# A change to a kernel

A Trainium2 kernel in Tile. Each change is traced through the code before it is run; then its result is given, and at the end why.

## The inputs

From the reference program:

~~~python
D_MODEL = 1024
BATCH = 1
SEQ = 512
DEPTH = 1
GRID_W = 64
D_MIX = 256
N_BRANCH = 4
EPS = 1e-6
HY_ORDER = 2
HY_SHORT = 3
HY_BANDS = 16
HY_EMB = 2 * HY_BANDS + 1
HY_FFN = 64
HY_TARGET = 1e-2
HY_FAST_DECAY = 0.3
HY_SLOW_DECAY = 1.5
FN_GROUPS = 4
MLA_HEADS = 4
MLA_NOPE = 64
MLA_ROPE = 32
MLA_V = 64
MLA_Q_RANK = 256
MLA_KV_RANK = 128
ROPE_THETA = 10000.0
Q_BLOCK = 128
NA_HEADS = 4
NA_HEAD_DIM = D_MIX // NA_HEADS
NA_WIN_R = 8
NA_WIN_C = 16
N_EXPERTS = 16
EC_CAPACITY_FACTOR = 2
D_FF_EXPERT = 1024
PLE_DIM = 256
HY_COLS = 3 * D_MIX
FN_COLS = D_MIX
NA_COLS = 3 * D_MIX
GATE_COLS = N_BRANCH * D_MODEL
IN_SIZES = (HY_COLS, FN_COLS, MLA_Q_RANK, MLA_KV_RANK, MLA_ROPE, NA_COLS, GATE_COLS)
IN_COLS = sum(IN_SIZES)
kernel_name = "hybrid_hyena_fnet_mla_natten_ec_moe_encoder"
~~~

The reference program's inputs, by name, type and shape:

~~~text
x: float32 [1, 512, 1024]
p: float32 [1, 1, 512, 256]
norm1_g: float32 [1, 1024]
w_in: float32 [1, 1024, 6304]
b_gate: float32 [1, 4096]
hy_conv_w: float32 [1, 3, 768]
hy_conv_b: float32 [1, 768]
hf_w1: float32 [1, 33, 64]
hf_b1: float32 [1, 64]
hf_freq: float32 [1, 2, 64]
hf_w2: float32 [1, 64, 64]
hf_b2: float32 [1, 64]
hf_w3: float32 [1, 64, 1024]
hy_skip: float32 [1, 2, 256]
q_norm_g: float32 [1, 256]
w_uq: float32 [1, 256, 384]
kv_norm_g: float32 [1, 128]
w_ukv: float32 [1, 128, 512]
rpb: float32 [1, 4, 15, 31]
w_br: float32 [1, 4, 256, 1024]
w_out: float32 [1, 1024, 1024]
norm2_g: float32 [1, 1024]
w_router: float32 [1, 1024, 16]
w_e_gate: float32 [1, 16, 1024, 1024]
w_e_up: float32 [1, 16, 1024, 1024]
w_e_down: float32 [1, 16, 1024, 1024]
norm3_g: float32 [1, 1024]
w_ple_gate: float32 [1, 1024, 1024]
w_ple_proj: float32 [1, 256, 1024]
final_g: float32 [1024]
~~~

## The kernel

This version passes the check below. Parts that the changes do not touch are left out, as marked.

~~~python
import math
from contextlib import ExitStack, contextmanager, nullcontext
import numpy as np
import concourse.bass as bass
from concourse import mybir
F32 = mybir.dt.float32
F32R = mybir.dt.float32r
I32 = mybir.dt.int32
U32 = mybir.dt.uint32
AF = mybir.ActivationFunctionType
ALU = mybir.AluOpType
AX = mybir.AxisListType
PSUM = bass.MemoryType.PSUM
DRAM = bass.MemoryType.DRAM
D = 1024
T = 512
R, C = 8, 64
EPS = 1e-6
NEG = -1.0e30
TWO_PI_1 = 6.28125
TWO_PI_2 = float(np.float32(2 * math.pi - 6.28125))
TWO_PI_3 = float(np.float32(2 * math.pi - 6.28125 - float(np.float32(2 * math.pi - 6.28125))))
MAGIC = 12582912.0
PI_CLAMP = 3.1415925
TP = np.arange(T)
NAT = (TP % R) * C + TP // R
PAR = np.array([r * C + 2 * c2 + par for par in range(2) for c2 in range(32) for r in range(8)])
BIG = 14
HEAP = 26
MB = 11
NP = 14
LP = 100
FN = (2, 4)
XW = (1, 5, 7)
PW = (3,)
KS = 4
WARM = 4
SOLO = (14, 15)
NEARLY = 8
SM = {}
def _smalls_layout():
    off = 0
    for name, n in (("g1", 8), ("bg", 32), ("cw0", 6), ("cw1", 6), ("cw2", 6), ("cb", 6), ("sk", 4), ("qg", 2),
                    ("kg", 1), ("g3", 8), ("g2", 8), ("fr0", 1), ("fr1", 1), ("fb1", 1), ("fb2", 1)):
        SM[name] = (off, n)
        off += n
    return off
NSM = _smalls_layout()
def shape_constants():
    f = np.arange(256)
    c = {}
    tok = PAR.reshape(4, 128)
    ang = 2 * np.pi * (f[None, None, :] + 0.5) * tok[:, :, None] / 1024.0
    c["c_ht"] = np.concatenate([np.cos(ang), np.sin(ang)], axis=2)
    fi = f.reshape(2, 128)
    ai = 2 * np.pi * (fi[:, :, None] + 0.5) * PAR[None, None, :] / 1024.0
    c["c_hi"] = np.stack([np.cos(ai), np.sin(ai)], axis=2) / 512.0
    fo = np.array([r * C + cc for cc in range(C) for r in range(4)])
    af = 2 * np.pi * ((fo[None, None, :] * tok[:, :, None]) % 512) / 512.0
    c["c_ft"] = np.concatenate([np.cos(af), np.sin(af)], axis=2)
    a64 = 2 * np.pi * np.outer(np.arange(64), np.arange(64)) / 64.0
    sc = 1.0 / math.sqrt(512 * 64)
    cc64 = np.zeros((128, 256))
    for g in range(2):
        s = slice(64 * g, 64 * g + 64)
        cc64[s, 64 * g:64 * g + 64] = np.cos(a64) * sc
        cc64[s, 128 + 64 * g:128 + 64 * g + 64] = -np.sin(a64) * sc
    c["c_c64"] = cc64
    f32 = np.float32
    inv = (f32(10000.0) ** (-np.arange(0, 32, 2, dtype=f32) / f32(32))).astype(f32)
    ra = (np.arange(T, dtype=f32)[:, None] * inv).astype(f32)[NAT].T.astype(np.float64)
    co = np.concatenate([np.cos(ra), np.cos(ra)])
    si = np.concatenate([-np.sin(ra), np.sin(ra)])
    c["c_rope"] = np.stack([np.tile(co, (4, 1)), np.tile(si, (4, 1))], axis=1)
    t01 = np.linspace(0.0, 1.0, T, dtype=f32)
    bands = np.linspace(1e-4, 15, 16, dtype=f32)
    za = ((f32(2.0 * math.pi) * np.arange(T, dtype=f32))[:, None] * bands).astype(f32) / f32(T)
    z = np.concatenate([t01[:, None], np.cos(za.astype(np.float64)), -np.sin(za.astype(np.float64))], axis=1)
    c["c_z"] = z[PAR].T
    mx, mn = math.log(1e-2) / 0.3, math.log(1e-2) / 1.5
    dl = np.abs(np.linspace(mn, mx, 256, dtype=f32))
    win = np.exp(-(t01[:, None] * dl).astype(np.float64))
# ... lines 83 to 93 left out
        masks.append(np.repeat(np.where(ok, 0.0, NEG), 8, axis=1))
# ... lines 95 to 97 left out
    c["c_nat"] = np.tile(NAT[None, :], (128, 1))
    return {k: np.ascontiguousarray(v, dtype=np.float32) for k, v in c.items()}
def layouts(inp):
# ... lines 101 to 129 left out
    o["w_out"] = a["w_out"][0].reshape(4, 2, 128, 2, 512).transpose(3, 0, 2, 1, 4).reshape(8, 128, 1024)
    sm = np.zeros((128, NSM), np.float32)
    def put(name, v):
        off, n = SM[name]
        v = np.asarray(v).reshape(n, -1).T
        sm[:v.shape[0], off:off + n] = v
    put("g1", a["norm1_g"][0])
    put("bg", a["b_gate"][0])
# ... lines 138 to 142 left out
    put("kg", a["kv_norm_g"][0])
    put("g3", a["norm3_g"][0])
    put("g2", a["norm2_g"][0])
    put("fr0", a["hf_freq"][0, 0])
    put("fr1", a["hf_freq"][0, 1])
    put("fb1", a["hf_b1"][0])
    put("fb2", a["hf_b2"][0])
    o["sm"] = sm
    o["hf_w1"] = a["hf_w1"][0]
    o["hf_w2"] = a["hf_w2"][0]
# ... lines 153 to 157 left out
    gate, up = (a[k][0].reshape(16, 8, 128, 1024) for k in ("w_e_gate", "w_e_up"))
    o["w_gu"] = np.concatenate([gate, up], axis=3)
    o["w_dn"] = a["w_e_down"][0].reshape(16, 4, 2, 128, 1024).transpose(0, 1, 3, 2, 4).reshape(16, 4, 128, 2048)
    o["w_ple_gate"] = a["w_ple_gate"][0].reshape(8, 128, 1024)
    o["w_ple_proj"] = a["w_ple_proj"][0].reshape(2, 128, 1024)
    o["pT"] = a["p"][0, 0][NAT].T.reshape(2, 128, T).transpose(1, 0, 2)
# ... lines 164 to 166 left out
def in_order(tc, nc, mark, engine):
    last, on = None, False
    for i in list(nc.cur_bb.bb.instructions):
        if on and i.engine == engine:
            if last is not None:
                tc.add_manual_dep(i, last.name, mybir.DependencyInfo(
                    mybir.DependencyClass.NoSync, mybir.DependencyReason.DATA), reason="in order")
            last = i
        on = on or i is mark
def body(tc, nc, A, out):
    with ExitStack() as ctx:
        _body(ctx, tc, nc, A, out)
def _body(ctx, tc, nc, A, out):
    act, dve, pool, pe, sp = nc.scalar, nc.vector, nc.gpsimd, nc.tensor, nc.sync
    p0 = ctx.enter_context(tc.tile_pool(name="p0", bufs=1))
    dram = ctx.enter_context(tc.tile_pool(name="dram", bufs=1, space=DRAM))
    psum = ctx.enter_context(tc.tile_pool(name="psum", bufs=1, space=PSUM))
    NBANK = {"mm": 2, "pj": 1, "y": 1, "b": 2, "t": 2}
    def ps(tag):
        return psum.tile([128, 512], F32, name=f"ps_{tag}", tag=tag, bufs=NBANK[tag])
    sm = p0.tile([128, NSM], F32, name="sm")
    act.dma_start(sm, A["sm"])
    ident = p0.tile([128, 128], F32, name="ident")
    ones = p0.tile([128, 1], F32, name="ones")
    dve.memset(ones, 1.0)
    rfil = p0.tile([128, 4], F32, name="rfil")
    tiny = ctx.enter_context(tc.tile_pool(name="tiny", bufs=1))
    rbs = p0.tile([128, 512], F32, name="rbs")
    def S(name, i=0):
        o, n = SM[name]
        return sm[:, o + i:o + i + 1]
    act.activation(rfil[:, 0:1], ones, AF.Sin, scale=ones)
    dve.memset(rbs, 0.0)
    warm = ps("y")
    for i in range(WARM):
        pe.matmul(warm, rbs[:, 0:128], rbs, start=True, stop=True)
    hbg = p0.tile([128, 32], F32, name="hbg")
    dve.tensor_scalar(hbg, sm[:, SM["bg"][0]:SM["bg"][0] + 32], 0.5, None, op0=ALU.mult)
    def small(n, tag, dt=F32, bufs=8):
        return tiny.tile([128, 16], dt, name=tag, tag=tag, bufs=bufs)[:, :n]
    def rows(ap, b):
        return bass.AP(tensor=ap.tensor, offset=ap.offset + b * 16 * D, ap=[[D, 16], [C * D, 8], [1, D]])
    def rstd(v, scale, out=None, tag="r"):
        n = v.shape[1]
        ve = small(n, tag + "v", bufs=2)
        dve.tensor_scalar(ve, v, scale, EPS, op0=ALU.mult, op1=ALU.add)
        i = small(n, tag + "i", I32, bufs=2)
        dve.tensor_scalar(i, ve.bitcast(I32), 1, None, op0=ALU.arith_shift_right)
        dve.tensor_scalar(i, i, -1.0, 1597463007.0, op0=ALU.mult, op1=ALU.add)
        if n == 1:
            dve.tensor_scalar(ve, ve, -0.5, None, op0=ALU.mult)
        y = i.bitcast(F32)
        t = small(n, tag + "t", bufs=2)
        for it in range(3):
            if n == 1:
                dve.scalar_tensor_tensor(t, y, ve, y, op0=ALU.mult, op1=ALU.mult)
            else:
                dve.tensor_mul(t, y, y)
                dve.scalar_tensor_tensor(t, t, -0.5, ve, op0=ALU.mult, op1=ALU.mult)
            y2 = y if it < 2 else out if out is not None else small(n, tag + "o", bufs=2)
            dve.scalar_tensor_tensor(y2, t, 1.5, y, op0=ALU.add, op1=ALU.mult)
            y = y2
        return y
    def row_bcast(r, tag="b"):
        p = ps(tag)
        for b in range(4):
            pe.matmul(p[:, b * 128:(b + 1) * 128], r[:, b:b + 1].to_broadcast([128, 128]), ident,
                      start=True, stop=True)
        return p
    ring = ctx.enter_context(tc.tile_pool(name="ring", bufs=3))
    mpool = ctx.enter_context(tc.tile_pool(name="mp", bufs=1))
    def MT(name, dt=F32):
        return mpool.tile([128, 512], dt, name=name, tag="m", bufs=MB)
    def YT(name, dt=F32R):
        return mpool.tile([128, 512], dt, name=name, tag="y", bufs=8)
    ctxL = ctx.enter_context(ExitStack())
    ctxR = ctx.enter_context(ExitStack())
    hpool = ctxL.enter_context(tc.tile_pool(name="hT", bufs=1))
    wsp = ctxL.enter_context(tc.tile_pool(name="wsplit", bufs=2))
    gp = ctxL.enter_context(tc.tile_pool(name="gp", bufs=1))
    rb = ctxL.enter_context(tc.tile_pool(name="rb", bufs=4))
    ctxB = ctxR.enter_context(ExitStack())
    pin = ctxB.enter_context(tc.tile_pool(name="pin", bufs=8, side="right"))
    heap = ctxB.enter_context(tc.tile_pool(name="heap", bufs=HEAP, side="right"))
    def H(name, dt=F32):
        return heap.tile([128, 512], dt, name=name, tag="h")
    def PIN(name):
        return pin.tile([128, 512], F32, name=name, tag="p")
    def U_():
        return gp.tile([128, 528], F32, name="U", tag="U", bufs=2)
    wq = {}
    spare = []
    def room():
        if not spare:
            t = ring.tile([128, 2048], F32, name="w", tag="w")
            spare.extend([t[:, 0:1024], t[:, 1024:2048]])
        return spare.pop(0)
    def wload(key, src):
        t = room()
        sp.dma_start(t, src)
        wq[key] = t
    def wsplit(key):
        raw = wq.pop(key)
        hi = wsp.tile([128, 1024], F32R, name="whi", tag="whi")
        act.copy(hi, raw)
        lo = wsp.tile([128, 1024], F32R, name="wlo", tag="wlo")
        (pool if key in PW else dve).tensor_sub(lo, raw, hi.bitcast(F32))
        return hi, lo
    def split(name, v, alloc=H, eng=dve):
        n, w = v.shape
        hi = (YT if name == "ht" else alloc)(name + "h", F32R)[0:n, 0:w]
        lo = (YT if name == "P" else MT if name == "M" else alloc)(name + "l", F32R)[0:n, 0:w]
        act.copy(hi, v)
        eng.tensor_sub(lo, v, hi.bitcast(F32))
        return hi, lo
    def mms(p, w, ws, m, ms, start, stop):
        mm3(p, w[0][:, ws], w[1][:, ws], m[0][:, ms], m[1][:, ms], start, stop)
# ... lines 284 to 289 left out
    hhi = [hpool.tile([128, 512], F32R, name=f"hhi{k}") for k in range(8)]
    hlo = [hpool.tile([128, 512], F32R, name=f"hlo{k}") for k in range(8)]
    xt_ = []
    for k in range(8):
        t = PIN("xk")
        sp.dma_start(t, A["xT"][:, k])
        if k in XW:
            wload(XW.index(k), A["w_in"][XW.index(k)])
        xt_.append(t)
    w01 = []
    for k in range(8):
        act.activation(hhi[k], xt_[k], AF.Copy, scale=S("g1", k))
        dve.scalar_tensor_tensor(hlo[k], xt_[k], S("g1", k), hhi[k].bitcast(F32), op0=ALU.mult, op1=ALU.subtract)
        if k == 1:
            w01.append(wsplit(0))
# ... lines 305 to 307 left out
    for k in range(8):
        s2 = H("sq")
        act.activation(s2, xt_[k], AF.Square)
        if sq is None:
            sq = s2
        else:
            dve.tensor_add(sq, sq, s2)
    w3 = [H("w3a"), H("w3b")]
    for o in range(2):
        sp.dma_start(w3[o][0:64], A["hf_w3"][:, o * 512:(o + 1) * 512])
    win = []
    for i in range(4):
        t = YT("win", F32)
        sp.dma_start(t, A["c_win"][:, i])
        win.append(t)
    ht = []
    for i in range(4):
        t = H("ht")
        sp.dma_start(t, A["c_ht"][i])
        ht.append(t)
    for m in range(3, 6):
# ... lines 329 to 333 left out
    def sin_layer(p, fr, fb):
        a = H("sa")[0:64]
        dve.tensor_scalar(a, p, S(fb)[0:64], S(fr)[0:64], op0=ALU.add, op1=ALU.mult)
        k = H("sk")[0:64]
        dve.tensor_scalar(k, a, 1.0 / (2 * math.pi), MAGIC, op0=ALU.mult, op1=ALU.add)
        dve.tensor_scalar(k, k, MAGIC, None, op0=ALU.subtract)
        for c in (TWO_PI_1, TWO_PI_2, TWO_PI_3):
            dve.scalar_tensor_tensor(a, k, -c, a, op0=ALU.mult, op1=ALU.add)
        dve.tensor_scalar(a, a, PI_CLAMP, -PI_CLAMP, op0=ALU.min, op1=ALU.max)
        act.activation(a, a, AF.Sin)
        return a
    def mm3(p, whi, wlo, mhi, mlo, start, stop):
        pe.matmul(p, whi, mhi, start=start, stop=False)
        pe.matmul(p, whi, mlo, start=False, stop=False)
        pe.matmul(p, wlo, mhi, start=False, stop=stop)
    def proj(whi, wlo, tag="mm"):
        p = ps(tag)
        for k in range(8):
            s = slice(k * 128, (k + 1) * 128)
            mm3(p, whi[:, s], wlo[:, s], hhi[k], hlo[k], k == 0, k == 7)
        return p
    def proj_in(m, dst, view=None):
        p = proj(*(w01[m] if m < 3 else wsplit(m)), "pj" if m == 2 else "mm")
        if view is None:
            dve.tensor_mul(dst, p, rbs)
        else:
            dve.tensor_mul(view(dst), p.rearrange("p (c a r) -> p a c r", a=2, r=8),
                           rbs.rearrange("p (c a r) -> p a c r", a=2, r=8))
    UC = []
    for m in range(6):
        U = U_()
# ... lines 365 to 369 left out
        t1 = H("c1")
        act.activation(t1, U[:, 8:520], AF.Identity, bias=S("cb", m), scale=S("cw1", m))
        dve.scalar_tensor_tensor(t1, U[:, 0:512], S("cw0", m), t1, op0=ALU.mult, op1=ALU.add)
        uc = H("uc")
# ... lines 374 to 383 left out
        if m == FN[1]:
            p = ps("b")
            pe.matmul(p[0:64], w1[0:64, 64:128], h1, start=True, stop=True)
            h2 = split("h2", sin_layer(p[0:64], "fr1", "fb2"))
            w3 = [split("w3", w3[o][0:64]) for o in range(2)]
    ht = [split("ht", t) for t in ht]
    Pt, Mt = [], []
    prs = ps("t")
    for i in range(4):
        fb = []
        for o in range(2):
            p = ps("b")
            mms(p, h2, slice(i * 128, (i + 1) * 128), w3[o], slice(0, 512), True, True)
            f = H("fb")
            dve.tensor_mul(f, p, win[i])
            fb.append(f)
        P_, M_, Q_ = H("P"), H("M"), H("Q")
# ... lines 401 to 408 left out
        Qs = Q_
        Pt.append(split("P", P_, eng=dve))
        Mt.append(split("M", M_, eng=dve))
    for j in range(4):
        pe.matmul(prs[:, j:j + 1], Qs[:, j * 128:(j + 1) * 128], ones, start=True, stop=True)
    rstd(prs[:, 0:4], 1.0, out=rfil)
    KR, KI = [], []
    for fc in range(2):
        fs = slice(fc * 128, (fc + 1) * 128)
        fi = slice(256 + fc * 128, 256 + (fc + 1) * 128)
        for src, sl, dst in ((Pt, fs, KR), (Mt, fi, KI)):
            pr = []
            for par in (1, 0):
# ... lines 422 to 424 left out
                if par:
                    od = H("od")
                    act.copy(od, p)
            kk = [MT("K0"), MT("K1")]
            dve.tensor_add(kk[0], p, od)
            dve.tensor_sub(kk[1], p, od)
            dst.append(kk)
    hi_t = []
    for fc in range(2):
        r = []
        for tab in range(2):
            t = H("hi")
            sp.dma_start(t, A["c_hi"][fc, :, tab])
            r.append(t)
        hi_t.append(r)
    def long_conv(z, o):
# ... lines 441 to 483 left out
        for c in range(2):
# ... lines 485 to 493 left out
            t = H("cv")
            act.activation(t, p, AF.Identity, bias=0.0, scale=rfil[:, o * 2 + c:o * 2 + c + 1])
            dve.scalar_tensor_tensor(t, z[c], S("sk", o * 2 + c), t, op0=ALU.mult, op1=ALU.add)
            res.append(t)
        return res
    Y = {}
    @contextmanager
    def later(n):
        c = tc.cur_priority
        tc.cur_priority = c + n
        yield
        if n:
            tc.cur_priority = c
    def put_y(n, c, t):
        hi = YT("yh")
        act.copy(hi, t)
        lo = YT("yl")
        dve.tensor_sub(lo, t, hi.bitcast(F32))
        Y[n, c] = hi, lo
    z = UC[4:6]
    cv = long_conv(z, 0)
# ... lines 515 to 526 left out
    M = [MT(f"M{d}") for d in range(8)]
    first = [True] * 8
    def gates(n):
        wbr = []
        for d in range(8):
            wload(("g", n, d), A["w_in"][18 + n * 8 + d])
            t = rb.tile([128, 256], F32, name="wb", tag="wb")
            sp.dma_start(t, A["w_br"][n * 8 + d])
            wbr.append(t)
        for d in range(8):
            bh = rb.tile([128, 256], F32R, name="bh", tag="bh", bufs=2)
            act.copy(bh, wbr[d])
            bl = rb.tile([128, 256], F32R, name="bl", tag="bl", bufs=2)
            dve.tensor_sub(bl, wbr[d], bh.bitcast(F32))
            p = proj(*wsplit(("g", n, d)))
            g = gp.tile([128, 512], F32, name="sg", tag="sg", bufs=3)
            dve.tensor_mul(g, p, rbs)
            act.activation(g, g, AF.Tanh, bias=hbg[:, n * 8 + d:n * 8 + d + 1], scale=0.5)
            q = ps("pj")
            for c in range(2):
                s = slice(c * 128, (c + 1) * 128)
                mm3(q, bh[:, s], bl[:, s], Y[n, c][0], Y[n, c][1], c == 0, c == 1)
            if first[d]:
                dve.scalar_tensor_tensor(M[d], g, 1.0, q, op0=ALU.add, op1=ALU.mult)
                first[d] = False
            else:
                dve.scalar_tensor_tensor(g, g, 1.0, q, op0=ALU.add, op1=ALU.mult)
                dve.tensor_add(M[d], M[d], g)
# ... lines 555 to 557 left out
    for i in range(2):
        sp.dma_start(rpb[i].rearrange("p (h m) -> p h m", h=2), A["rpb"][:, 2 * i:2 * i + 2])
    mk = [H("mk0"), H("mk1")]
    sp.dma_start(mk[0][:, 0:448], A["c_mask"][:, 0:448])
    sp.dma_start(mk[1][:, 0:192], A["c_mask"][:, 448:640])
    BM = {}
    for typ, (m0, nk, mt, mo) in enumerate(((64, 192, 0, 0), (0, 256, 0, 192), (0, 192, 1, 0))):
# ... lines 565 to 591 left out
    KB = ((0, 24, 0), (8, 32, 1), (24, 32, 1), (40, 24, 2))
    PIECES = (((0, 64, 0, 0), (64, 192, 1, 0)), ((0, 128, 1, 0), (128, 256, 2, 0)),
              ((0, 128, 2, 0), (128, 256, 3, 0)), ((0, 128, 3, 0), (128, 192, 0, 64)))
    for pair in range(2):
        py = ps("y")
# ... lines 597 to 641 left out
    for i in range(2):
        t = H("rope")
        sp.dma_start(t, A["c_rope"][:, i])
        rope.append(t)
    wuq = []
    for k in range(2):
        t = H("wuq")
        sp.dma_start(t, A["w_uq"][:, k])
        wuq.append(split("wuq", t))
    wukv = H("wukv")
    sp.dma_start(wukv, A["w_ukv"])
    wukv = split("wukv", wukv)
    cs_, sq_ = [], []
# ... lines 655 to 691 left out
    for m in range(4):
# ... lines 693 to 695 left out
        if m < 2:
            act.copy(qT[2 * m][0:64], p[0:64])
            act.copy(qT[2 * m + 1][0:64], p[64:128])
        else:
            t = H("qpe")
            dve.tensor_mul(t, p, rope[m - 2])
# ... lines 702 to 710 left out
    V = [H("V0"), H("V1")]
# ... lines 712 to 718 left out
    for pair in range(2):
        PT = {}
        for hh in range(2):
            h = 2 * pair + hh
            q_, k_ = split("qT", qT[h][0:96], eng=dve), split("kT", kT[h][0:96], eng=dve)
            Pq = []
            for b in range(4):
# ... lines 726 to 732 left out
                sm_ = small(1, "msm", bufs=4)
                act.activation(t, p, AF.Exp, bias=nm, scale=sc, accum_out=sm_)
                ri = small(1, "mri", bufs=4)
                dve.reciprocal(ri, sm_)
# ... lines 737 to 756 left out
    for i in range(4):
        t = H("ft")
        sp.dma_start(t, A["c_ft"][i])
        ft.append(split("ft", t))
    c64 = H("c64")
    sp.dma_start(c64[:, 0:256], A["c_c64"])
    c64 = split("c64", c64[:, 0:256])
    ut = []
# ... lines 765 to 793 left out
        tv = t.rearrange("p (c r) -> p c r", r=8)
        pv = p[:, 0:256].rearrange("p (c r) -> p c r", r=4)
        xv = xo[:, 0:256].rearrange("p (c r) -> p c r", r=4)
        dve.tensor_add(tv[:, :, 0:4], pv, xv)
        dve.tensor_sub(tv[:, :, 4:8], pv, xv)
        put_y(1, c, t)
    ctxB.close()
    xr = ctx.enter_context(tc.tile_pool(name="xr", bufs=1, side="right", reuse_waits="tile"))
    X = [xr.tile([128, D], F32, name=f"X{b}") for b in range(4)]
    nat = xr.tile([128, T], F32, name="nat")
    ia = xr.tile([128, 32], F32, name="ia")
    iap = xr.tile([128, 8], F32, name="iap")
    iai = xr.tile([128, 8], I32, name="iai")
    wr = xr.tile([128, 8, 16], F32, name="wr")
    wo = ctxR.enter_context(tc.tile_pool(name="wo", bufs=8, side="right", reuse_waits="tile"))
    def load_out(half):
        r_ = []
        for kp in range(4):
            wload("o", A["w_out"][half * 4 + kp])
            raw = wq.pop("o")
            for kk in range(2):
                r = raw[:, kk * 512:(kk + 1) * 512]
                hi = wo.tile([128, 512], F32R, name="woh", tag="woh")
                act.copy(hi, r)
                lo = wo.tile([128, 512], F32R, name="wol", tag="wol")
                dve.tensor_sub(lo, r, hi.bitcast(F32))
                r_.append((hi, lo))
        return r_
    gates(2)
    gates(1)
    for b in range(4):
        sp.dma_start(X[b], rows(A["x"], b))
    wout = [load_out(0)]
    ctxL.close()
    xl = ctx.enter_context(tc.tile_pool(name="xl", bufs=1, reuse_waits="tile"))
    def XH(name, dt=F32):
        return xl.tile([128, 512], dt, name=name, tag="x", bufs=8)
    xT = [[XH("xT"), XH("xT")] for b in range(4)]
    xe = xl.tile([128, D], F32, name="xe")
    grow = xl.tile([128, D], F32, name="grow")
    same = xl.tile([128, 64], F32, name="same")
    one = xl.tile([128, 128], F32, name="one")
    e6 = [xl.tile([128, 64], F32, name=f"e6{i}") for i in range(2)]
    WG = [xl.tile([128, D], F32, name=f"WG{k}") for k in range(8)]
    zp = ctx.enter_context(tc.tile_pool(name="zp", bufs=4, reuse_waits="tile"))
    h2d = dram.tile([T, D], F32, name="h2d")
    def ZT(name):
        return zp.tile([128, D], F32, name=name, tag="z")
    pT = ZT("pT")
    wpp = [ZT("wpp") for k in range(2)]
    def bcast_row(t, ap):
        act.dma_start(t, bass.AP(tensor=ap.tensor, offset=ap.offset, ap=[[0, 128], [1, D]]))
    MG = []
    for d in range(8):
        hi = YT(f"Mh{d}")
        act.activation(hi, M[d], AF.Copy, scale=0.5)
        lo = MT("Ml", F32R)
        dve.scalar_tensor_tensor(lo, M[d], 0.5, hi.bitcast(F32), op0=ALU.mult, op1=ALU.subtract)
        MG.append((hi, lo))
    wout.append(load_out(1))
    act.dma_start(wr, A["w_router"])
    act.dma_start(pT, A["pT"].rearrange("p k t -> p (k t)"))
    for k in range(2):
        act.dma_start(wpp[k], A["w_ple_proj"][k])
    for k in range(8):
        dve.tensor_scalar(wr[:, k, :], wr[:, k, :], S("g2", k), None, op0=ALU.mult)
    bcast_row(grow, A["g2b"])
    act.dma_start(nat, A["c_nat"])
    act.dma_start(one, A["c_rev"])
    lgw = [xl.tile([128, 64], F32, name=f"lgw{i}") for i in range(2)]
    for i in range(2):
        dve.memset(lgw[i], 0.0)
    h2 = [rbs, MT("h2")]
    def last_rows(h):
        s = slice(h * 512, (h + 1) * 512)
        dve.scalar_tensor_tensor(h2[h], X[3][:, s], r2[:, 3:4], grow[:, s], op0=ALU.mult, op1=ALU.mult)
        act.dma_start(rows(h2d[:], 3)[:, :, s], h2[h])
    ss = small(8, "ss", bufs=1)
    r2 = small(4, "r2", bufs=1)
    lgp = ps("y")
    aTp = ps("pj")
    def sumsq(t, acc, junk):
        act.activation(junk, t, AF.Square, accum_out=acc)
    for half in range(2):
        s = slice(half * 512, (half + 1) * 512)
        for b in range(4):
            p = ps("mm")
# ... lines 881 to 894 left out
            if half == 1:
# ... lines 896 to 909 left out
                sm_ = small(1, "rsm", bufs=2)
                act.activation(lg, l_, AF.Exp, bias=mx, scale=r, accum_out=sm_)
                ri = small(1, "rri", bufs=2)
                dve.reciprocal(ri, sm_)
# ... lines 914 to 921 left out
    big = ctx.enter_context(tc.tile_pool(name="big", bufs=BIG // 2, side="right", reuse_waits="tile"))
# ... lines 923 to 928 left out
        dve.max(vals[:, s], v)
        if i < 7:
            dve.match_replace(out=w, in_to_replace=vals[:, s], in_values=v, imm_value=-1.0)
        dve.max_index(idx[:, s], vals[:, s], v)
    idf = xe[0:64, 448:576]
    twice = [idx[r].rearrange("p (i k) -> p i k", i=1).to_broadcast([32, 2, 64]) for r in (slice(0, 32), slice(32, 64))]
    dve.tensor_copy(idf[0:32].rearrange("p (i k) -> p i k", i=2), twice[0])
    dve.tensor_scalar(idf[32:64].rearrange("p (i k) -> p i k", i=2), twice[1], 256.0, None, op0=ALU.add)
    dve.tensor_copy(vals[:, 64:128], vals[:, 0:64])
    p = ps("t")
    pe.transpose(p[:, 0:64], idf, ident[0:64, 0:64])
    pe.transpose(p[:, 64:128], vals, ident[0:64, 0:64])
    tv = same.rearrange("p (a h e) -> p a h e", a=2, h=2)
    act.copy(tv, p[:, 0:128].rearrange("p (a h e) -> p a h e", a=2, h=2)[:, :, :, 0:16])
    p = ps("t")
    pv = p[:, 0:32].rearrange("p (a e) -> p a e", a=2)
    merge = pe.matmul(pv, one, tv[:, :, 1, :], start=True, stop=True)
    m = lgw[0][:, 16:32]
    dve.tensor_tensor(m, tv[:, 1, 0], pv[:, 1], op=ALU.is_ge)
    d = lgw[1][:, 16:32]
    dve.tensor_sub(d, tv[:, 0, 0], pv[:, 0])
    dve.tensor_mul(d, d, m)
    for par in range(2):
        r = slice(par * 64, (par + 1) * 64)
        dve.tensor_add(iai[r], d[r].rearrange("p (a b) -> p a b", b=2)[:, :, par],
                       pv[r, 0].rearrange("p (a b) -> p a b", b=2)[:, :, par])
    dve.tensor_tensor(ia[:, 16:32], tv[:, 1, 0], pv[:, 1], op=ALU.max)
    dve.tensor_add(ia[:, 0:16], d, pv[:, 0])
    for par in range(2):
        r = slice(par * 64, (par + 1) * 64)
        cast = dve.tensor_copy(iap[r], ia[r, 0:16].rearrange("p (a b) -> p a b", b=2)[:, :, par])
    for b in range(3):
        hb = ZT("h2")
        dve.scalar_tensor_tensor(hb, X[b], r2[:, b:b + 1], grow, op0=ALU.mult, op1=ALU.mult)
        act.dma_start(rows(h2d[:], b), hb)
    with tc.issue_after(last.ins):
        last_rows(1)
    dst = [small(1, f"dst{i}", bufs=1) for i in range(2)]
    dsti = [small(1, f"dsti{i}", I32, bufs=1) for i in range(2)]
    for i, e in enumerate(SOLO):
        dve.tensor_scalar(dst[i], ia[:, e:e + 1], 2.0, None, op0=ALU.mult)
        dve.tensor_scalar(dst[i][64:128], dst[i][64:128], 1.0, None, op0=ALU.add)
        dve.tensor_copy(dsti[i], dst[i])
    for k in range(8):
        sp.dma_start(WG[k], A["w_ple_gate"][k])
        act.activation(WG[k], WG[k], AF.Copy, scale=S("g3", k))
    def parts(hi, lo, v, eng=dve):
        act.copy(hi, v)
        eng.tensor_sub(lo, v, hi.bitcast(F32))
    def xpart(b, i):
        p = ps("t")
        for k in range(4):
            pe.transpose(p[:, k * 128:(k + 1) * 128], X[b][:, (4 * i + k) * 128:(4 * i + k + 1) * 128], ident)
        xps[b, i] = MT("xTh", F32R), YT("xTl")
        parts(*xps[b, i], p)
    nsplit = 0
    def gsplit(k, h, eng=dve):
        nonlocal nsplit
        if nsplit < 2:
            gh_.append((MT if nsplit else XH)("gh", F32R))
            gl_.append((MT if nsplit else XH)("gl", F32R))
        hi, lo = gh_[nsplit % 2], gl_[nsplit % 2]
        nsplit += 1
        parts(hi, lo, WG[k][:, h * 512:(h + 1) * 512], eng)
        return hi, lo
    xps, Z, zb = {}, [], {}
    def base(i, k0, k1):
        bp, h = divmod(i, 2)
        if k0 == 0:
            zb[i] = [ps("b"), ps("b")]
            if h == 0:
                z = place()
                Z.extend([z[:, 0:1024], z[:, 1024:2048]])
        for k in range(k0, k1):
            gh, gl = gsplit(k, h)
            for j in range(2):
                hi, lo = xps[2 * bp + j, k // 4]
                t = slice((k % 4) * 128, (k % 4 + 1) * 128)
                mm3(zb[i][j], hi[:, t], lo[:, t], gh, gl, k == 0, k == 7)
        if k1 == 8:
            for j in range(2):
                act.copy(Z[2 * bp + j][:, h * 512:(h + 1) * 512], zb[i][j])
    gh_, gl_ = [], []
    n_w = 0
    def place():
        nonlocal n_w
        n_w += 1
        if n_w % (BIG // 2 + 3) < 3:
            t = ring.tile([128, 2048], F32, name="w", tag="w")
        else:
            t = big.tile([128, 2048], F32, name="w2", tag="w2")
        return t
    def wtile(src):
        t = place()
        sp.dma_start(t, src)
        return t[:, 0:1024], t[:, 1024:2048]
    ys = [MT("ys"), MT("ys")]
    sg = XH("sg")
    hd = XH("hd").rearrange("p (a b c) -> p a b c", a=4, b=2)
    def fetch(j):
        return pool.indirect_dma_start(out=xe, out_offset=None, in_=h2d[:],
                                       in_offset=bass.IndirectOffsetOnAxis(ap=iai[:, j:j + 1], axis=0))
    def turn(j):
        r_ = []
        for i in range(2):
            p = ps("t")
            for k in range(4):
                c = slice((4 * i + k) * 128, (4 * i + k + 1) * 128)
                pe.transpose(p[:, k * 128:(k + 1) * 128], xe[:, c], ident)
            t = XH("xt")
            act.copy(t, p)
            r_.append(t)
        return r_
    def halves(t):
        return [t[:, 0:512], t[:, 512:1024]]
    def early(k):
        if k < 2:
            return [XH("we"), XH("we")]
        if k < 4:
            return [YT("we", F32), YT("we", F32)]
        return [MT("we"), MT("we")]
    def load(e):
        wg, wu, wd = [], [], []
        for k in range(8):
            if e == 1 and k == 0:
                for i, w in enumerate((wg, wu)):
                    w.append([YT("we", F32) for h in range(2)])
                    for h in range(2):
                        c = i * 1024 + h * 512
                        sp.dma_start(w[0][h], A["w_gu"][e, k, :, c:c + 512])
            else:
                for w, t in zip((wg, wu), wtile(A["w_gu"][e, k])):
                    w.append(halves(t))
        for k in range(8):
            if e == 0 and k < NEARLY:
                wd.append(early(k))
                for h in range(2):
                    c = (k % 2) * 1024 + h * 512
                    sp.dma_start(wd[k][h], A["w_dn"][e, k // 2, :, c:c + 512])
            elif k % 2 == 0:
                wd.extend(halves(w) for w in wtile(A["w_dn"][e, k // 2]))
        return wg, wu, wd
    def up_part(e, xts, w2, acc, k0, k1):
        for k in range(k0, k1):
            x = xts[k // 4][:, (k % 4) * 128 + (e % 2) * 64:(k % 4) * 128 + (e % 2 + 1) * 64]
            for t, w in zip(acc, w2):
                for h in range(2):
                    pe.matmul(t[h * 64:(h + 1) * 64], x, w[k][h], start=k == 0, stop=k == 7)
    def gated(acc):
        act.activation(sg, acc[0], AF.Silu)
        dve.tensor_mul(sg, sg, acc[1])
    def up(e, xts):
        wg, wu, wd = load(e)
        acc = ps("mm"), ps("mm")
        up_part(e, xts, (wg, wu), acc, 0, 8)
        gated(acc)
        return wd
    def paired(y, lt, w, k0=0, k1=8, order=range(8)):
        for n, k in list(enumerate(order))[k0:k1]:
            for h in range(2):
                pe.matmul(y[h * 64:(h + 1) * 64], lt[:, k % 4, k // 4, :], w[k][h],
                          start=n == 0, stop=n == 7)
    def hidden():
        p = ps("t")
        for k in range(4):
            pe.transpose(p[:, k * 128:(k + 1) * 128], sg[:, k * 128:(k + 1) * 128], ident)
        act.copy(hd.rearrange("p a b c -> p (a b c)"), p)
    def down(e, wd):
        y = ps("y")
        paired(y, hd, wd)
        if e >= NP:
            return y
        r = slice((e % 2) * 64, (e % 2 + 1) * 64)
        for h in range(2):
            hs = slice(h * 64, (h + 1) * 64)
            act.activation(ys[h][r], y[hs], AF.Copy, scale=ia[hs, 16 + e:17 + e])
    def scatter(s_, hi, lo, add):
        for b in range(4):
            for h in range(2):
                p = ps(("b", "pj", "b", "y")[(2 * b + h) % 4])
                t = s_[:, b * 128:(b + 1) * 128]
                pe.matmul(p, t, hi[h], start=True, stop=False)
                pe.matmul(p, t, lo[h], start=False, stop=True)
                s = slice(h * 512, (h + 1) * 512)
                dve.tensor_add(add[b][:, s], add[b][:, s], p)
    def spread(j):
        sel = MT("sel", F32R)
        dve.tensor_scalar(sel, nat, iap[:, j:j + 1], None, op0=ALU.is_equal)
        yh, yl = [[MT("yh", F32R) for h in range(2)] for i in range(2)]
        for h in range(2):
            parts(yh[h], yl[h], ys[h])
        scatter(sel, yh, yl, X)
    def half(t, q, h):
        if h:
            dve.tensor_scalar(t, q, 0.5, None, op0=ALU.mult)
        else:
            act.activation(t, q, AF.Copy, scale=0.5)
    def project(blocks):
        for b in blocks:
            for h in range(2):
                q = ps(("pj", "y")[h])
                for k in range(2):
                    pe.matmul(q, pT[:, k * 512 + b * 128:k * 512 + (b + 1) * 128],
                              wpp[k][:, h * 512:(h + 1) * 512], start=k == 0, stop=k == 1)
                half(pp[b][h], q, 0)
    def project_rows():
        pg = MT("pg")
        pool.indirect_dma_start(out=pg[:, 0:256], out_offset=None, in_=A["p"],
                                in_offset=bass.IndirectOffsetOnAxis(ap=iai[:, 7:8], axis=0))
# ... lines 1138 to 1149 left out
    def embed():
        for i in range(2):
            r = slice(i * 64, (i + 1) * 64)
            with tc.issue_after(cast.ins):
                for j in range(2):
                    dve.tensor_copy(one[r, j * 64:(j + 1) * 64], ident[r, r])
        p = ps("t")
        for i, e in enumerate(SOLO):
            v = p[:, i * 64:(i + 1) * 64]
            pe.matmul(v, ia[0:64, e:e + 1].to_broadcast([64, 128]), ident[0:64, 0:64], start=True, stop=True)
            dve.tensor_scalar(e6[i], v, iap[:, 6:7], None, op0=ALU.is_equal)
        dve.tensor_scalar(same, p[:, 64:128], ia[:, 14:15], None, op0=ALU.is_equal)
    def gather():
        s1, sT = MT("s1"), MT("sT", F32R)
        dve.tensor_scalar(s1, nat, iap[:, 7:8], None, op0=ALU.is_equal)
        p = ps("t")
        for b in range(4):
            pe.transpose(p[:, b * 128:(b + 1) * 128], s1[:, b * 128:(b + 1) * 128], ident)
        act.copy(sT, p)
        q = [ps("b"), ps("b")]
        for b in range(4):
            t = sT[:, b * 128:(b + 1) * 128]
            for h in range(2):
                hi, lo = MT("xh", F32R), MT("xl", F32R)
                parts(hi, lo, X[b][:, h * 512:(h + 1) * 512])
                pe.matmul(q[h], t, hi, start=b == 0, stop=False)
                pe.matmul(q[h], t, lo, start=False, stop=b == 3)
        for i in range(2):
            for h in range(2):
                (dve.tensor_copy if h else act.copy)(xg[i][h * 64:(h + 1) * 64], q[h][i * 64:(i + 1) * 64])
    def spread_rows(m, y, t):
        q = ps("b")
        for h in range(2):
            pe.matmul(q[h * 64:(h + 1) * 64], m[h], y[h], start=True, stop=True)
        dve.tensor_add(t, t, q)
    def row_sums(v, tag, junk):
        a = small(2, tag + "a", bufs=2)
        for i in range(2):
            s = slice(i * 256, (i + 1) * 256)
            sumsq(v[:, s], a[:, i:i + 1], junk[:, s])
        return a
    def row_rstd(a, tag):
        q = ps("t")
        for i in range(2):
            pe.matmul(q[:, 0:1], one, a[:, i:i + 1], start=i == 0, stop=i == 1)
        return rstd(q[:, 0:1], 1.0 / D, tag=tag)
    def finish_start(x_, xgT, junk):
        for i in range(2):
            p = ps("t")
            s = slice(i * 256, (i + 1) * 256)
            for k in range(2 * i, 2 * i + 2):
                pe.transpose(p[:, k * 128:(k + 1) * 128], x_[:, k * 128:(k + 1) * 128], ident)
            act.copy(xgT[:, s], p[:, s])
        return row_sums(x_, "u", junk)
    def finish_factor(a):
        r = row_rstd(a, "u")
        dve.tensor_scalar(r, r, 0.5, None, op0=ALU.mult)
        return r
    def finish_gate(c, xgT, k0, k1):
        paired(c, xgT.rearrange("p (a b c) -> p a b c", a=4, b=2), [halves(w) for w in WG], k0, k1,
               (0, 4, 1, 5, 2, 6, 3, 7))
    def finish_gated(i, x_, c, r, zg, junk):
        for s in (slice(0, 256), slice(256, 512)):
            act.activation(zg[:, s], c[:, s], AF.Tanh, scale=r)
            dve.scalar_tensor_tensor(zg[:, s], zg[:, s], 1.0, ppg[i][:, s], op0=ALU.add, op1=ALU.mult)
            dve.tensor_add(x_[:, s], x_[:, s], zg[:, s])
        a = row_sums(x_, "w", junk)
        dve.tensor_mul(x_, x_, fin)
        return a
    def finish_end(x_, a):
        dve.tensor_scalar(x_, x_, row_rstd(a, "w"), None, op0=ALU.mult)
    pp = [None, None, halves(grow), halves(ZT("pp3"))]
    with later(LP), tc.issue_after(merge.ins):
        project((2, 3))
    g = fetch(0)
    xts = turn(0)
    mark = nc.cur_bb.bb.instructions[-1]
    for e in range(NP):
        wd = up(e, xts)
        if e % 2 == 0 and e:
            spread(e // 2 - 1)
        if e in (2, 3):
            pp[e - 2] = [YT("PP", F32) for i in range(2)]
            project((e - 2,))
        if e == 1:
            ppg = [rbs, MT("ppg")]
            project_rows()
        if e == 10:
            with tc.issue_after(g.ins):
                embed()
        if e == 12:
            xg = [MT("xg") for i in range(2)]
            gather()
        hidden()
        if e % 2:
            nxt = turn(e // 2 + 1)
        else:
            g = fetch(e // 2 + 1)
        down(e, wd)
        if e % 2:
            xts = nxt
    wg, wu, wd = load(14)
    acc = ps("mm"), ps("mm")
    up_part(14, xts, (wg, wu), acc, 0, 2)
# ... lines 1254 to 1264 left out
    base(0, 4, 8)
    y = down(14, wd)
    y14, xgT = xe[:, 0:512], xe[:, 512:1024]
    act.activation(y14, y, AF.Copy, scale=ia[:, 30:31])
    dve.tensor_add(xg[0], xg[0], y14)
    fin = MT("fin")
    for h in range(2):
        hs = slice(h * 64, (h + 1) * 64)
# ... lines 1273 to 1277 left out
    spread_rows([same[0:64], same[64:128]], [y14[0:64], y14[64:128]], xg[1])
    a14 = finish_start(xg[0], xgT, y14)
    for b in range(2, 4):
        xpart(b, 0)
    wd = up(15, xts)
    r14 = finish_factor(a14)
    for b in range(2, 4):
# ... lines 1285 to 1287 left out
    base(2, 4, 8)
    y = down(15, wd)
    xgT2, zg2 = XH("xgT"), XH("zg")
    for i in range(2):
        s = slice(i * 256, (i + 1) * 256)
        dve.scalar_tensor_tensor(xg[1][:, s], y[:, s], ia[:, 31:32], xg[1][:, s], op0=ALU.mult, op1=ALU.add)
    c14 = ps("pj")
    finish_gate(c14, xgT, 0, 8)
    a15 = finish_start(xg[1], xgT2, zg2)
    a14 = finish_gated(0, xg[0], c14, r14, y14, xgT)
    base(3, 0, 4)
    r15 = finish_factor(a15)
# ... lines 1300 to 1314 left out
    for b in range(4):
        s4 = small(2, "s4", bufs=2)
        for h in range(2):
            s = slice(h * 512, (h + 1) * 512)
            z = Z[b][:, s]
            act.activation(z, z, AF.Tanh, scale=r3[:, b:b + 1])
            dve.scalar_tensor_tensor(z, z, 1.0, pp[b][h], op0=ALU.add, op1=ALU.mult)
            dve.tensor_add(X[b][:, s], X[b][:, s], z)
# ... lines 1323 to 1326 left out
        for h in range(2):
            s = slice(h * 512, (h + 1) * 512)
            dve.scalar_tensor_tensor(X[b][:, s], X[b][:, s], r4, gfb[h], op0=ALU.mult, op1=ALU.mult)
        sp.dma_start(rows(out, b), X[b])
    for i in range(2):
        pool.indirect_dma_start(out=out.rearrange("t (h d) -> (t h) d", h=2),
                                out_offset=bass.IndirectOffsetOnAxis(ap=dsti[i], axis=0), in_=xg[i], in_offset=None)
_OUT = "out_0_dram"
def kernel(**inputs):
# ... lines 1336 to 1340 left out
    for name, v in layouts(inputs).items():
        key = f"in_{name}_dram"
        arrays[key] = v
        aps[name] = nc.dram_tensor(key, v.shape, mybir.dt.from_np(v.dtype), kind="ExternalInput").ap()
    out = nc.dram_tensor(_OUT, (T, D), F32, kind="ExternalOutput").ap()
# ... lines 1346 to 1350 left out
~~~

## The check

Each version is built for the chip and then run in the instruction-level simulator with its race detector on. The run must end, and the outputs must be finite and agree with the reference within bounds. A version can fail by a data race, a semaphore race, a deadlock, NaN or inf, wrong values, a read of memory that it has not written, or a refusal by the build. The simulator fills memory that was never written with NaN and refuses most reads of bytes that still belong to an earlier tile. Tile gives a tile its slot at its first write; tiles of one tag take their slots in the order in which the code first writes them, while other ready work may be reordered; a deadlock over slots is found when the kernel is built.

## Change 1, to the kernel above

~~~diff
--- before.py
+++ after.py
@@ -36,7 +36,9 @@
 KS = 4
 WARM = 4
 SOLO = (14, 15)
-NEARLY = 8
+AGAIN = ((1, 0), (2, 0), (2, 1))
+N_ALL = 14 * 12 - 8 + 8 + 4
+TAIL = (4, 5, 6) + 6 * (7,) + (7,) + (4, 5, 6) + 5 * (7,)
 SM = {}
 def _smalls_layout():
     off = 0
@@ -834,7 +836,7 @@
     same = xl.tile([128, 64], F32, name="same")
     one = xl.tile([128, 128], F32, name="one")
     e6 = [xl.tile([128, 64], F32, name=f"e6{i}") for i in range(2)]
-    WG = [xl.tile([128, D], F32, name=f"WG{k}") for k in range(8)]
+    wgp = ctx.enter_context(tc.tile_pool(name="wgp", bufs=4, reuse_waits="tile"))
     zp = ctx.enter_context(tc.tile_pool(name="zp", bufs=4, reuse_waits="tile"))
     h2d = dram.tile([T, D], F32, name="h2d")
     def ZT(name):
@@ -969,12 +971,9 @@
         dve.tensor_scalar(dst[i], ia[:, e:e + 1], 2.0, None, op0=ALU.mult)
         dve.tensor_scalar(dst[i][64:128], dst[i][64:128], 1.0, None, op0=ALU.add)
         dve.tensor_copy(dsti[i], dst[i])
-    for k in range(8):
-        sp.dma_start(WG[k], A["w_ple_gate"][k])
-        act.activation(WG[k], WG[k], AF.Copy, scale=S("g3", k))
-    def parts(hi, lo, v, eng=dve):
+    def parts(hi, lo, v):
         act.copy(hi, v)
-        eng.tensor_sub(lo, v, hi.bitcast(F32))
+        dve.tensor_sub(lo, v, hi.bitcast(F32))
     def xpart(b, i):
         p = ps("t")
         for k in range(4):
@@ -982,16 +981,18 @@
         xps[b, i] = MT("xTh", F32R), YT("xTl")
         parts(*xps[b, i], p)
     nsplit = 0
-    def gsplit(k, h, eng=dve):
+    def gsplit(k, h):
         nonlocal nsplit
         if nsplit < 2:
             gh_.append((MT if nsplit else XH)("gh", F32R))
             gl_.append((MT if nsplit else XH)("gl", F32R))
         hi, lo = gh_[nsplit % 2], gl_[nsplit % 2]
         nsplit += 1
-        parts(hi, lo, WG[k][:, h * 512:(h + 1) * 512], eng)
+        v = WG[k][:, h * 512:(h + 1) * 512]
+        act.activation(hi, v, AF.Copy, scale=S("g3", k))
+        dve.scalar_tensor_tensor(lo, v, S("g3", k), hi.bitcast(F32), op0=ALU.mult, op1=ALU.subtract)
         return hi, lo
-    xps, Z, zb = {}, [], {}
+    xps, Z, zb, WG = {}, [], {}, []
     def base(i, k0, k1):
         bp, h = divmod(i, 2)
         if k0 == 0:
@@ -1013,11 +1014,12 @@
     def place():
         nonlocal n_w
         n_w += 1
-        if n_w % (BIG // 2 + 3) < 3:
-            t = ring.tile([128, 2048], F32, name="w", tag="w")
-        else:
-            t = big.tile([128, 2048], F32, name="w2", tag="w2")
-        return t
+        pos = (n_w - 1) % 14 if n_w <= N_ALL else TAIL[n_w - N_ALL - 1]
+        if pos < 4:
+            return wgp.tile([128, 2048], F32, name="w3", tag="w3")
+        if pos < 7:
+            return ring.tile([128, 2048], F32, name="w", tag="w")
+        return big.tile([128, 2048], F32, name="w2", tag="w2")
     def wtile(src):
         t = place()
         sp.dma_start(t, src)
@@ -1050,18 +1052,24 @@
     def load(e):
         wg, wu, wd = [], [], []
         for k in range(8):
-            if e == 1 and k == 0:
+            if (e, k) in AGAIN:
+                T_ = YT if e == 1 else MT
                 for i, w in enumerate((wg, wu)):
-                    w.append([YT("we", F32) for h in range(2)])
+                    w.append([T_("we", F32) for h in range(2)])
                     for h in range(2):
                         c = i * 1024 + h * 512
-                        sp.dma_start(w[0][h], A["w_gu"][e, k, :, c:c + 512])
+                        sp.dma_start(w[k][h], A["w_gu"][e, k, :, c:c + 512])
             else:
                 for w, t in zip((wg, wu), wtile(A["w_gu"][e, k])):
                     w.append(halves(t))
+        if e == 14:
+            for i in range(4):
+                t = place().rearrange("p (k d) -> p k d", k=2)
+                sp.dma_start(t, A["w_ple_gate"][2 * i:2 * i + 2].rearrange("k p d -> p k d"))
+                WG.extend([t[:, 0], t[:, 1]])
         for k in range(8):
-            if e == 0 and k < NEARLY:
-                wd.append(early(k))
+            if e == 0 or (e == 1 and k >= 6):
+                wd.append([YT("we", F32), YT("we", F32)] if e else early(k))
                 for h in range(2):
                     c = (k % 2) * 1024 + h * 512
                     sp.dma_start(wd[k][h], A["w_dn"][e, k // 2, :, c:c + 512])
@@ -1193,13 +1201,15 @@
         for i in range(2):
             pe.matmul(q[:, 0:1], one, a[:, i:i + 1], start=i == 0, stop=i == 1)
         return rstd(q[:, 0:1], 1.0 / D, tag=tag)
+    g3 = sm[:, SM["g3"][0]:SM["g3"][0] + 8].rearrange("p (b a c) -> p a b c", b=2, c=1)
     def finish_start(x_, xgT, junk):
         for i in range(2):
             p = ps("t")
             s = slice(i * 256, (i + 1) * 256)
             for k in range(2 * i, 2 * i + 2):
                 pe.transpose(p[:, k * 128:(k + 1) * 128], x_[:, k * 128:(k + 1) * 128], ident)
-            act.copy(xgT[:, s], p[:, s])
+            dve.tensor_mul(*(v[:, s].rearrange("p (a b c) -> p a b c", a=2, b=2) for v in (xgT, p)),
+                           g3[:, 2 * i:2 * i + 2].to_broadcast([128, 2, 2, 64]))
         return row_sums(x_, "u", junk)
     def finish_factor(a):
         r = row_rstd(a, "u")
~~~

### Trace

1. The diff in order.
- Constants: `NEARLY` goes; `AGAIN`, `N_ALL` and `TAIL` arrive.
- `xl`: eight `WG` tiles of 4 KiB leave; pool `wgp` (tag `w3`, 4 slots of 8 KiB) arrives.
- The block that loaded and scaled `WG` goes; `parts` and `gsplit` lose `eng`.
- `gsplit` scales by g3 itself; `WG` becomes an empty list.
- `place()` picks among `wgp`, `ring` (3 slots) and `big` (7 slots) by a position.
- `load`: three gate/up pieces go to tags `y` or `m`; `WG` is loaded at e=14; expert 1's last two down pieces go to tag `y`.
- `finish_start` multiplies the transposed rows by g3 on VectorE.

2. Does the count reach `N_ALL` where intended? `14 * 12 - 8 + 8 + 4` is 172. Expert 0 places 8 (all its down pieces go through `early`). Expert 1 places 7 gate/up plus down k=0,2,4, so 10. Expert 2 places 6+4=10. Experts 3 to 13 place 11×12=132. The sum is 160. Expert 14 adds 8 gate/up and 4 `WG`, giving 172. The remaining calls are dn14 (4), `base(0,0,..)` (1), load(15) (12) and `base(2,0,..)` (1), so 18. `TAIL` has 3+6+1+3+5=18 entries, so the last index is 17 and nothing runs off its end.

3. Where does `WG` land? Calls 169..172 have (n-1)%14 = 0,1,2,3, so all four are `w3` tiles. The previous `w3` tiles are calls 155..158: gate/up k=6,7 and two down tiles of expert 13. Their last readers, `up(13)` and `down(13)`, stand before `load(14)`. `TAIL` never goes below 4, so nobody asks for `w3` again while `WG` lives.

4. Can the tail block on slots? Calls 161..168 (gu14) sit at positions 6 to 13: one `ring`, seven `big`. dn14 takes three ring tiles, freed by `down(13)` and by k=0 of `up_part(14, ...)`, and one big tile freed by k=1. Z0 then takes a big slot and keeps it to the end. gu15 takes five big and three ring tiles; the ring ones need `down(14)`, which is written before `up(15)`. dn15 takes four big and Z2 one: five from the six slots that Z0 does not hold.
Would strict rotation hit Z0's slot? In the passing code Z0 was call 176 (163 for experts 0–13, 12 for load(14)), followed by ten `big` requests over seven slots with Z0 still held. That passed, so a free slot is picked rather than a fixed rotation, and here too ten follow. The lines of `base` calls between are left out, but `Z` is first written in `base(0, 4, 8)`, before `up(15)`. No cycle is visible.

5. Tag `y`, 8 slots. `early(2)` and `early(3)` hold four in expert 0, read by `down(0)`. load(1) stands after `down(0)` and wants 4 for (1,0) plus 4 for k=6,7: exactly 8. The older holders `Mh` end with the output product. Both PP pairs come after `up(2)` and `up(3)`, when these eight have been read by `up(1)` and `down(1)`. Each request is served by releases earlier in the code.

6. Tag `m`, `MB = 11`. load(2) wants 4 tiles for (2,0) and 4 for (2,1). Held then: `ys` (2, first written in `down(0)`) and `ppg` (1). That is 11 of 11. Could another `m` tile survive? `h2[1]` ends with the DMA in `last_rows(1)`; expert 0's eight end with `down(0)`; `pg` is local to `project_rows`. Part of `project_rows` is left out; the printed lines show only `ppg` leaving it. `spread(0)` needs five, but it is written after `up(2)`, which reads all eight. The fit is exact, yet satisfied.

7. Indices in `load`. For e=2, k=1, both `w` lists have length 1 before the append, so `w[k][h]` names the new pair. `c = i * 1024 + h * 512` picks gate or up. For e=1 down: k=0,2,4 extend to six entries, k=6,7 append two; source `w_dn[1, 3]` with column (k%2)*1024 is right. `early` is still defined; no printed line uses `NEARLY` after the change.

8. The `WG` DMA: `place()` viewed as [128,2,1024], source `w_ple_gate[2i:2i+2]` as p k d, also [128,2,1024]. `t[:, 0]` and `t[:, 1]` are chunks 2i and 2i+1, so `WG[k]` is chunk k. `WG` is filled in `load(14)`, before the printed `base(0, 4, 8)` and before both gate uses. The destination keeps partitions in dim 0, as the Trainium skill's SBUF page requires.

9. Is g3 applied exactly once on each path? In `gsplit`, `hi` is v·g3 and `lo` is v·g3 − hi, the form used for `hhi`/`hlo`. `finish_gate` now takes raw `WG`, so xgT must carry g3. `xg` rows are h*64+slot, holding features h*512+j. The transpose of block k gives column k*128+h*64+slot, so its feature chunk is 4h+k. `paired` reads `lt[:, k % 4, k // 4, :]`: a is block, b is h. `g3` view "p (b a c) -> p a b c" with b=2, c=1 yields column 4b+a. For i=1 the slice a=2,3 meets columns 256..511. This matches for every chunk. `row_sums` reads `x_`, which stays unscaled, as before.

10. Legality of that multiply. Output SBUF fp32, one PSUM input, one SBUF input: the Trainium skill's PSUM page allows one PSUM tensor input for a VectorE instruction. All start at partition 0. Free dims are 2,2,64, three, the number that `proj_in` uses with its "p a c r" views. The last step is 0 on an input only. The generator gives xgT then p, then g3 as the third argument. `sm` was loaded at the start.

11. Space: `WG` was 8×4096 = 32768 bytes per partition; `wgp` is 4×8192 = 32768. No growth. The region reuses closed left pools with `reuse_waits="tile"`, so the earliest gate/up DMAs wait for the readers of the old tiles.

12. Neighbours of the removed block: the SP loads and ScalarE scalings that waited on each other go with their tiles, and nothing printed reads `WG` between the old place and `load(14)`. Callers of `parts` and `base` pass no `eng`.

13. Weighing: the counts, indices and scaling agree. The riskiest new access is load(2)'s eight `m` tiles, an exact fit of 11 closed by `down(0)` and `up(1)`-era releases standing before it. The forecast is that it passes.

Verdict before the run: it passes the check (chance of passing: 85 in 100).

### Result

The version passed the check.

## Why change 1 passed

A near version deadlocked:

~~~text
DeadlockException: Deadlock detected!
Tile w_6819 (needed by I-6820, InstDMACopy from kernel.py::1025) is waiting for a slot of tag 'w' (without tag= or offset=, a tile's tag is its name) of pool 'ring' (bufs=3); all of that tag's slots are held by w_6471, w_6473, w_6475.
If the tiles on a line above must be live at the same time, raise bufs= for their tag or give some of them another tag.
  line 1356, in kernel: with _tile.TileContext(nc) as tc:
~~~

From that version to this one:

~~~diff
--- before.py
+++ after.py
@@ -39,5 +39,5 @@
 AGAIN = ((1, 0), (2, 0), (2, 1))
 N_ALL = 14 * 12 - 8 + 8 + 4
-TAIL = (7, 8, 9, 10, 11, 12, 13, 0, 1, 2, 7, 8, 9, 10, 0, 1, 2, 11)
+TAIL = (4, 5, 6) + 6 * (7,) + (7,) + (4, 5, 6) + 5 * (7,)
 SM = {}
 def _smalls_layout():
@@ -1016,8 +1016,8 @@
         n_w += 1
         pos = (n_w - 1) % 14 if n_w <= N_ALL else TAIL[n_w - N_ALL - 1]
-        if pos < 3:
+        if pos < 4:
+            return wgp.tile([128, 2048], F32, name="w3", tag="w3")
+        if pos < 7:
             return ring.tile([128, 2048], F32, name="w", tag="w")
-        if pos < 7:
-            return wgp.tile([128, 2048], F32, name="w3", tag="w3")
         return big.tile([128, 2048], F32, name="w2", tag="w2")
     def wtile(src):
~~~

The place most easily broken is slot choice after `WG` moves into shared tags. `load(14)` places `WG` as calls 169 to 172; (n_w - 1) % 14 gives 0, 1, 2, 3. In this version `if pos < 4:` sends all four to `wgp`, whose four slots were last used by expert 13 (calls 155 to 158). `TAIL` holds only 4 to 7, so nothing asks for `w3` while `WG` lives, and the later ring requests meet slots that `down(13)`, `up_part(14, ...)` and `down(14)` free.

In the near version `if pos < 3:` was the ring, so three `WG` tiles filled all three ring slots and the fourth went to `wgp`. Its `TAIL` then asked for the ring at 0, 1, 2: expert 15's third gate/up tile comes first. `WG` is read last by code written after `up(15)`: the second half of `base` and `finish_gate`. So `up(15)` waits for a ring slot, and the slot's release waits for readers behind `up(15)`. The message agrees: `w_6819`, a tile that a DMA writes, waits on tag 'w' with all three slots held by `w_6471`, `w_6473`, `w_6475`, likely the three `WG` tiles; it does not name them. The deciding rule, a slot being free only after its tile's last reader, comes from the message and the code. The near version gave no program, so nothing of it ran.

On a chip. No chip run of this version is shown, and a pass in the simulator leaves that open.

The trace in hindsight. Step 3 decided it: `WG` in four `w3` slots, and "`TAIL` never goes below 4". Step 4 closed the tail's ring and big requests. Recounted: 8+10+10+132=160, 172 after the `WG` tiles of `load(14)`, and 18 tail calls; ten `big` requests follow `Z` in old and new code. The two `base` calls at k0 = 0 in step 2, and the contents of `project_rows` in step 6, rest on left-out lines. The pass settles the exact fit of 11 in tag `m` and of 8 in tag `y`, and that Z0's held slot does not block the tail.

To carry over. When long-lived tiles move into rotating slot tags, number the allocations, find which tag each long-lived tile lands in, and check that each later request for that tag that must be served before the tile's last reader has another slot of the tag that is free or comes free.
